# A change to a kernel

A Trainium2 kernel in raw Bass. Each change is traced through the code before it is run; then its result is given, and at the end why.

## The inputs

From the reference program:

~~~python
D_MODEL = 1024
BATCH = 1
SEQ = 2048
DEPTH = 1
MEM_LEN = 256
GLA_HEADS = 4
GLA_DK = D_MODEL // 16
GLA_DV = D_MODEL // 8
GLA_KW = GLA_HEADS * GLA_DK
GLA_WIDTH = GLA_HEADS * GLA_DV
GLA_GATE_RANK = 16
GLA_TAU = 16.0
GLA_CHUNK = 64
CONV_CH = D_MODEL // 4
CONV_WIDTH = 3
XA_HEADS = 4
XA_DH = D_MODEL // 16
XA_WIDTH = XA_HEADS * XA_DH
MIX_WIDTH = GLA_WIDTH + CONV_CH + XA_WIDTH
IN_SIZES = (GLA_KW, GLA_KW, GLA_WIDTH, GLA_WIDTH, GLA_GATE_RANK,
            CONV_CH, CONV_CH, CONV_CH, XA_WIDTH)
IN_COLS = sum(IN_SIZES)
D_FF = 4 * D_MODEL
LN_EPS = 1e-5
RMS_EPS = 1e-6
kernel_name = "hybrid_gla_shortconv_memxattn_deepnorm"
_drawn_inputs = setup_inputs
def setup_inputs(seed: int = 0) -> dict:
    key = jax.random.key(seed)
    ks = jax.random.split(key, 20)
    f32 = jnp.float32
    beta = (8.0 * DEPTH) ** -0.25
    def nrm(k, shape, scale):
        return jax.random.normal(k, shape, f32) * scale
    L = DEPTH
    return {
        "x": jax.random.normal(ks[0], (BATCH, SEQ, D_MODEL), f32),
        "mem": jax.random.normal(ks[1], (BATCH, MEM_LEN, D_MODEL), f32),
        "w_in": nrm(ks[2], (L, D_MODEL, IN_COLS), D_MODEL ** -0.5),
        "w_gate_up": nrm(ks[3], (L, GLA_GATE_RANK, GLA_KW), GLA_GATE_RANK ** -0.5),
        "b_gate": nrm(ks[4], (L, GLA_KW), 0.1),
        "conv_w": nrm(ks[5], (L, CONV_WIDTH, CONV_CH), CONV_WIDTH ** -0.5),
        "gla_norm_g": 1.0 + nrm(ks[6], (L, GLA_DV), 0.02),
        "w_mem_kv": nrm(ks[7], (L, D_MODEL, 2 * XA_WIDTH), D_MODEL ** -0.5),
        "w_out": nrm(ks[8], (L, MIX_WIDTH, D_MODEL), beta * MIX_WIDTH ** -0.5),
        "ln1_g": 1.0 + nrm(ks[9], (L, D_MODEL), 0.02),
        "ln1_b": nrm(ks[10], (L, D_MODEL), 0.02),
        "w_ff1": nrm(ks[11], (L, D_MODEL, D_FF), D_MODEL ** -0.5),
        "w_ff2": nrm(ks[12], (L, D_FF, D_MODEL), beta * D_FF ** -0.5),
        "ln2_g": 1.0 + nrm(ks[13], (L, D_MODEL), 0.02),
        "ln2_b": nrm(ks[14], (L, D_MODEL), 0.02),
    }
def setup_inputs(seed=0):
    import zlib
    import numpy as np
    out = dict(_drawn_inputs(seed))
    spreads = {}
    factors = {'b_gate': 6.1,
     'gla_norm_g': 22.899,
     'ln1_g': 2.734,
     'ln1_b': 2.766,
     'ln2_g': 7.522,
     'ln2_b': 7.883,
     'mem': 3.957,
     'w_mem_kv': 3.886}
    for name, (base, spread) in spreads.items():
        noise = np.random.default_rng([zlib.crc32(name.encode()), seed]).standard_normal(out[name].shape)
        drawn = base * np.exp(spread * noise) if base else spread * noise
        out[name] = __import__('jax').numpy.asarray(drawn.astype(out[name].dtype))
    for name, factor in factors.items():
        out[name] = (out[name] * factor).astype(out[name].dtype)
    return out
~~~

## The kernel

This version passes the check below. Parts that the changes do not touch are left out, as marked.

~~~python
from contextlib import ExitStack
import concourse.bass as bass
from concourse import mybir
F32 = mybir.dt.float32
F32R = mybir.dt.float32r
U8 = mybir.dt.uint8
ALU = mybir.AluOpType
ACT = mybir.ActivationFunctionType
AX_X = mybir.AxisListType.X
P = 128
BLK = 512
CH = 128
# ... lines 13 to 20 left out
RING = 4
# ... lines 22 to 35 left out
def three_products(pe):
    def three(dst, a_hi, a_lo, b_hi, b_lo, first, last, onto=False):
        pe.matmul(dst, a_hi, b_lo, start=first, stop=False, skip_group_check=onto)
        pe.matmul(dst, a_lo, b_hi, start=False, stop=False, skip_group_check=onto)
        return pe.matmul(dst, a_hi, b_hi, start=False, stop=last, skip_group_check=onto)
    return three
def hybrid_layer(nc, x, mem, w_in, w_gate_up, b_gate, conv_w, gla_norm_g, w_mem_kv, w_out,
                 ln1_g, ln1_b, w_ff1, w_ff2, ln2_g, ln2_b, normed, out):
    S, D = x.shape[1], x.shape[2]
    KT = D // P
# ... lines 46 to 64 left out
    def slot_source(j):
        for half, j0 in ((0, J_OUT_A), (1, J_OUT_B)):
            if j0 <= j < j0 + 4:
                k = 2 * K_ORDER[j - j0]
                return wout_v[:, k:k + 2, 512 * half:512 * half + 512]
# ... lines 70 to 72 left out
    with ExitStack() as ctx:
        def sb(name, shape, dt=F32):
            return ctx.enter_context(nc.sbuf_tensor(name, shape, dt))
        def sem(name):
            return ctx.enter_context(nc.semaphore(name))
        raw = sb("raw", [P, RAW, 1024])
        w_hi = sb("w_hi", [P, RING, 1024], F32R)
        w_lo = sb("w_lo", [P, RING, 1024], F32R)
# ... lines 81 to 131 left out
        rows = sb("rows", [P, 4, D])
# ... lines 133 to 172 left out
        main_banks = ctx.enter_context(nc.psum_tensor("main", [P, RING, 512], F32))
        main = [main_banks[:, i, :] for i in range(RING)]
        sc_banks = ctx.enter_context(nc.psum_tensor("sc", [P, 2, 512], F32))
        sc = [sc_banks[:, i, :] for i in range(2)]
# ... lines 177 to 181 left out
        main_free = [sem(f"main_free{i}") for i in range(RING)]
# ... lines 183 to 200 left out
        ff.banks, ff.main_banks, ff.sc_banks = [sc[0], sc[1], ob, aux], main_banks, sc_banks
# ... lines 202 to 207 left out
        ff.w_sum, ff.slot_used = sem("w_sum"), sem("slot_used")
        ff.sem, ff.raw, ff.w_hi, ff.w_lo, ff.ident, ff.eps_ln = sem, raw, w_hi, w_lo, ident, eps_ln
# ... lines 210 to 226 left out
        def turn(t, j):
# ... lines 228 to 278 left out
        def _(pool):
            pool.memset(ident[:, :], 0.0).then_inc(const_step, 1)
            pool.dma_start(rows[:, 2, :], mem[0, 0:P, :]).then_inc(mem_landed[0], 16)
# ... lines 282 to 284 left out
            pool.dma_start(rows[:, 3, :], mem[0, P:2 * P, :]).then_inc(mem_landed[1], 16)
            for j in range(2):
                pool.dma_start(rows[:, j, :], x_rows[P * j:P * j + P, :]).then_inc(x_landed[j], 16)
# ... lines 288 to 290 left out
            for dst, src in ((low_raw, win_v[:, :, COL_LOW:COL_LOW + RANK]),
# ... lines 292 to 295 left out
                with nc.allow_non_contiguous_dma(reason="a few short rows, once"):
                    pool.dma_start(dst, src).then_inc(small_landed, 16)
            for c in range(2):
                with nc.allow_non_contiguous_dma(reason="a few short rows, once"):
# ... lines 300 to 305 left out
            for m in range(2):
                pool.wait_ge(sc_done[0], m + 1)
                pool.wait_ge(sc_done[1], m + 1)
                pool.dma_start(rows[:, 2 + m, :], x_rows[P * (2 + m):P * (3 + m), :]).then_inc(x_landed[2 + m], 16)
            pool.wait_ge(const_step, 2)
            for l, s in enumerate(LEVELS[:6]):
# ... lines 312 to 315 left out
            for l, s in enumerate(LEVELS[:6]):
# ... lines 317 to 322 left out
            def load_rows(t, j, landed):
                pool.nop(nofuse=True)
                pool.dma_start(rows[:, j, :], x_rows[bass.ds(BLK * t + P * j, P), :]).then_inc(landed[j], 16)
# ... lines 326 to 328 left out
            def store_normed(t, j):
                pool.wait_ge(ln_out, 4 * (t - 1) + j + 1)
                pool.nop(nofuse=True)
                pool.dma_start(normed[bass.ds(BLK * (t - 1) + P * j, P), :], rows[:, j, :]).then_inc(stored[j], 16)
# ... lines 333 to 376 left out
        def _(pe):
            three = three_products(pe)
            def transposes(u_sc, j):
                for b in range(2):
                    pe.wait_ge(sc_free[b], u_sc)
                    for k in range(4):
                        src = rows[:, j, P * (4 * b + k):P * (4 * b + k) + P]
                        ins = pe.transpose(sc[b][:, P * k:P * k + P], src, ident[:, :])
                    ins.then_inc(sc_done[b], 1)
            def column_quarter(t, j, q):
                if q == 0:
                    pe.wait_ge(lo_done, slot_n(t, j) + 1)
                    pe.wait_ge(main_free[j % 4], turn(t, j))
                hi = w_hi[:, j % RING, :].rearrange("p (k n) -> p k n", k=KT)
                lo = w_lo[:, j % RING, :].rearrange("p (k n) -> p k n", k=KT)
                for k in (2 * q, 2 * q + 1):
                    ins = three(main[j % 4][:, :], hi[:, k, :], lo[:, k, :], xT_hi[:, k, :], xT_lo[:, k, :],
# ... lines 394 to 399 left out
            def row_piece(t, j0, i, c, a_hi, a_lo, kt0):
# ... lines 401 to 403 left out
                if i == 0:
                    pe.wait_ge(main_free[c], turn(t, j0))
                hi = w_hi[:, j % RING, :].rearrange("p (k n) -> p k n", k=2)
                lo = w_lo[:, j % RING, :].rearrange("p (k n) -> p k n", k=2)
                tok = slice(P * c, P * c + P)
                for k in range(2):
                    ins = three(main[c][:, :], a_hi[:, kt0 + k, tok], a_lo[:, kt0 + k, tok], hi[:, k, :],
                                lo[:, k, :], i == 0 and k == 0, i == 3 and k == 1)
                if i == 3:
                    ins.then_inc(main_done, 1)
                elif c == 3:
# ... lines 415 to 427 left out
            def score(t, hp, c):
                tok = slice(CH * c, CH * c + CH)
# ... lines 430 to 433 left out
                for l in range(7):
                    if l == 0:
                        k_side = kT[:, hp, tok]
                    elif l < 6:
# ... lines 438 to 440 left out
                    for part in range(2 if l < 6 else 1):
                        keys = slice(64 * part, 64 * part + 64)
                        for e in range(2):
                            head = slice(64 * e, 64 * e + 64)
                            ins = pe.matmul(sc[e][keys, 64 * l:64 * l + 64], k_side[head, keys],
                                            q_lev[head, l, 64 * c:64 * c + 64], start=True, stop=True)
                for part in range(2):
                    keys = slice(64 * part, 64 * part + 64)
                    for e in range(2):
                        head = slice(64 * e, 64 * e + 64)
# ... lines 451 to 454 left out
            def attend(t, hp, c):
                tok = slice(CH * c, CH * c + CH)
# ... lines 457 to 460 left out
                if hp == 0:
                    pe.wait_ge(main_free[c], turn(t, J_V) + 1)
# ... lines 463 to 476 left out
            def xattn_score(t, j):
                if j == 0:
                    for i in range(2):
                        pe.wait_ge(main_free[i], turn(t, J_XQ) + 1)
# ... lines 481 to 507 left out
            def mixer_block(t, with_out):
# ... lines 509 to 539 left out
                for j in range(4):
                    xattn_score(t, j)
                    for piece in parts[j][0]:
                        piece()
                    xattn_transpose(t, j)
                    for piece in parts[j][1]:
                        piece()
# ... lines 547 to 589 left out
            for i in range(2):
                pe.wait_ge(lo_done, i + 1)
                for k in range(KT):
                    hi = w_hi[:, i, P * k:P * k + P]
                    lo = w_lo[:, i, P * k:P * k + P]
                    ins = three(main[i][:, 0:M], hi, lo, xT_hi[:, k, 0:M], xT_lo[:, k, 0:M], k == 0, k == KT - 1)
                ins.then_inc(main_done, 1)
            for i in range(2):
                pe.wait_ge(lo_done, 3 + i)
                for m in range(2):
                    for k in range(4):
                        tok = slice(P * m, P * m + P)
                        ins = three(main[2 + m][:, 0:256], xT_hi[:, 4 * i + k, tok], xT_lo[:, 4 * i + k, tok],
                                    w_hi[:, 2 + i, 256 * k:256 * k + 256], w_lo[:, 2 + i, 256 * k:256 * k + 256],
# ... lines 604 to 615 left out
            for piece in range(32):
                half, i, c = piece // 16, piece // 4 % 4, piece % 4
                if half == 0 and c == 0:
                    pe.wait_ge(y_ready, 8 * (NBLK - 1) + K_READY[i])
                row_piece(NBLK, 4 * half, i, c, y_hi, y_lo, 2 * K_ORDER[i])
                if piece in X_PIECES:
                    x_transposes(pe, ff, X_PIECES.index(piece))
        def reuse(eng, t, j):
            if isinstance(t, int) and t == 0 and j < 16:
                if 4 <= j < 8:
                    eng.wait_ge(main_done, j - 3 if j < 6 else 4)
                elif j >= 12:
# ... lines 628 to 630 left out
            group = {0: 0, 8: 1, 16: 2}.get(p - p % 4)
            if isinstance(t, int) and t == NBLK and p >= 4:
                group = 1
            if p < 0 or group is None or p % 4 == 3:
                eng.wait_ge(main_done, slot_n(t, p) + 1)
            else:
                eng.wait_ge(row_used, 9 * t - 6 + 3 * group + p % 4 + 1)
        @block.scalar
        def _(act):
            def split(t, j):
                act.wait_ge(raw_landed[j % RAW], 16 * (raw_turn(t, j) + 1))
                reuse(act, t, j)
                act.activation(w_hi[:, j % RING, :], raw[:, j % RAW, :], ACT.Copy).then_inc(hi_done, 1)
# ... lines 644 to 651 left out
            def gate_in(t, i):
# ... lines 653 to 655 left out
                if i in (2, 5):
                    j = J_H0 if i == 2 else J_H1
                    act.wait_ge(main_free[j % 4], turn(t, j) + 1)
# ... lines 659 to 734 left out
            def normalise(t, c, steps):
# ... lines 736 to 742 left out
                act.activation(rows[:, c, :], rows[:, c, :], ACT.Identity, scale=rstd[:, c:c + 1],
                               bias=nmean[:, c:c + 1]).then_inc(ln_out, 1)
            def mixer_block(t, with_out, steps):
                for j in range(4):
# ... lines 747 to 750 left out
                    elif not with_out and j in (1, 2):
# ... lines 752 to 763 left out
                for j in range(4):
# ... lines 765 to 777 left out
                    elif with_out:
                        next_split(t, J_OUT_B + j - 1)
                    elif j >= 2:
# ... lines 781 to 901 left out
        def _(dve):
            def split(t, j):
                dve.wait_ge(hi_done, slot_n(t, j) + 1)
                dve.tensor_tensor(w_lo[:, j % RING, :], raw[:, j % RAW, :], w_hi[:, j % RING, :].bitcast(F32),
# ... lines 906 to 910 left out
            def xT_part(n, b, j):
                dve.wait_ge(xt_hi_done, n + 1)
                dst = (slice(None), slice(4 * b, 4 * b + 4), slice(P * j, P * j + P))
# ... lines 914 to 926 left out
            def exponents_q(t, hp):
                for l, s in enumerate(LEVELS):
# ... lines 929 to 946 left out
            def decayed(t, hp):
                for j in (J_Q + hp, J_K + hp):
                    dve.wait_ge(main_free[j % 4], turn(t, j) + 1)
                dve.wait_ge(exp_ready, 4 * t + 2 * hp + 1)
                for l, s in enumerate(LEVELS):
# ... lines 952 to 955 left out
                for l, s in enumerate(LEVELS[1:], 1):
# ... lines 957 to 959 left out
            def mask_scores(t, hp, c, steps):
# ... lines 961 to 969 left out
                for l, s in enumerate(LEVELS[:6]):
# ... lines 971 to 980 left out
            def update_state(t, hp, c):
                dve.wait_ge(aux_done, AUX_USES * t + AUX_GLA + AUX_PAIR * hp + 1 + c + 1)
                for e in range(2):
                    r = slice(64 * e, 64 * e + 64)
# ... lines 985 to 1000 left out
            def gated(t, g):
                j, use, i = GATE_TILE[g], (1, 2, 4, 5)[g], (3, 4, 6, 7)[g]
                dve.wait_ge(on_ready, 4 * t + g + 1)
                dve.wait_ge(main_free[j % 4], turn(t, j) + 1)
# ... lines 1005 to 1007 left out
            def conv_input(t, ch, j, steps):
# ... lines 1009 to 1012 left out
                dve.wait_ge(main_free[c_tile % 4], turn(t, c_tile) + 1)
                dve.tensor_tensor(u[:, ch, 2:BLK + 2], gin[:, ch, :], main[j % 4][:, :], ALU.mult
                                  ).then_inc(main_free[j % 4], 1)
            def conv(t, ch, j, steps):
                acc = y_raw[:, ch, :]
                h_tile = J_H0 if ch == 0 else J_H1
                dve.wait_ge(main_free[h_tile % 4], turn(t, h_tile) + 1)
# ... lines 1020 to 1030 left out
            def output_tile(t, j0, half, c):
                tile_done(t, j0 + c)
                if half == 0:
                    dve.wait_ge(res_landed[c], 16 * t)
                dst = rows[:, c, 512 * half:512 * half + 512]
                dve.scalar_tensor_tensor(out=dst, in0=dst, scalar=ALPHA, in1=main[c][:, :],
                                         op0=ALU.mult, op1=ALU.add).then_inc(main_free[c], 1)
            def statistics(t, j0, c, steps):
                dve.wait_ge(main_free[c], turn(t, j0) + 1)
                for i in range(2):
                    steps.mark(dve.bn_stats(stats[:, c, i, :], rows[:, c, 512 * i:512 * i + 512]))
# ... lines 1042 to 1061 left out
            def mixer_block(t, with_out, steps):
                for j in range(4):
# ... lines 1064 to 1067 left out
                    elif not with_out and j in (1, 2):
# ... lines 1069 to 1076 left out
                for j in range(4):
# ... lines 1078 to 1094 left out
                    elif with_out:
                        next_split(t, J_OUT_B + j - 1)
                    elif j >= 2:
# ... lines 1098 to 1214 left out
HALF_CHUNKS, CHUNKS, PRODUCTS = 8, 16, 7
EXPAND_SLOTS = PRODUCTS * CHUNKS
X_OF = (0, 4, 5, 3, 1, 2, 6)
X_STEPS = 8
X_PIECES = (2, 5, 8, 11, 14, 17, 20, 25)
PIECE_USE = (0, 0, 1, 1, 2, 2, 3, 4)
KF = 16
CONTRACT_SLOTS = PRODUCTS * KF
STARTS = (0, 1, 5)
TAIL = 4
TAIL_K = 3
# ... lines 1226 to 1234 left out
def load_x_piece(eng, ff, normed, q, half, at):
    dst = ff.x_piece_of[at][:, :].rearrange("p (k a j n) -> p k a j n", k=2, a=2, j=2)
    quarter, kt = q % 2, q // 2 % 4
    for k in range(2):
        t0 = 1024 * half + 512 * k + 256 * quarter
        for j in range(2):
            src = normed[t0:t0 + 256, 512 * j + P * kt:512 * j + P * kt + P].rearrange("(a p) n -> p a n", p=P)
            eng.dma_start(dst[:, k, :, j, :], src).then_inc(ff.x_piece_landed[at], 16)
def x_transposes(pe, ff, q):
    at = piece_set(q)
    banks = ff.xg_banks[q % 2] if q < X_STEPS else ff.xg_banks[1]
    use = PIECE_USE[q] if q < X_STEPS else q - 3
    src = ff.x_piece_of[at][:, :].rearrange("p (t j n) -> p t j n", t=4, j=2)
    pe.wait_ge(ff.x_piece_landed[at], 64 * (use + 1))
    if q >= X_STEPS:
        pe.wait_ge(ff.x_evac, 2 * q)
    elif q >= 2:
        pe.wait_ge(ff.x_evac, 2 * (q - 1))
    for j in range(2):
        for t in range(4):
            ins = pe.transpose(banks[j][:, P * t:P * t + P], src[:, t, j, :], ff.ident[:, :])
        ins.then_inc(ff.xg_done, 1)
def x_evacuate(act, ff, q):
    at, kt = piece_set(q), q // 2 % 4
    banks = ff.xg_banks[q % 2] if q < X_STEPS else ff.xg_banks[1]
    ops = ff.x_ops_of[at]
    if q > X_STEPS:
        act.wait_ge(ff.xop_stored, 16 * (q - X_STEPS))
    elif q >= 2:
        act.wait_ge(ff.x_lo_done, q if q >= 7 else q - 1)
    for j in range(2):
        act.wait_ge(ff.xg_done, 2 * q + j + 1)
        act.activation(ops[:, 512 * j:512 * j + 512], banks[j][:, :], ACT.Identity,
# ... lines 1268 to 1276 left out
    dve.tensor_tensor(t2, b22, t1, ALU.subtract).then_inc(ff.x_sum, 1)
    dve.wait_ge(ff.x_sum, 4 * q + 3)
    dve.tensor_tensor(t4, b21, t2, ALU.subtract).then_inc(ff.x_sum, 1)
def x_parts(ff, q):
    kt, tok = q // 2, slice(256 * (q % 2), 256 * (q % 2) + 256)
    ops = ff.x_ops_of[piece_set(q)][:, 0:1792].rearrange("p (o n) -> p o n", o=7)
    return ops, ff.x_hi[:, kt, :, tok], ff.x_lo[:, kt, :, tok]
def x_high(act, ff, q):
    ops, hi, lo = x_parts(ff, q)
    act.wait_ge(ff.x_sum, 4 * q + 4)
    if q >= 6:
        act.wait_ge(ff.x_lo_done, 6)
    act.activation(hi, ops, ACT.Copy).then_inc(ff.x_hi_done, 1)
def x_low(dve, ff, q):
    ops, hi, lo = x_parts(ff, q)
    dve.wait_ge(ff.x_hi_done, q + 1)
    dve.tensor_tensor(lo, ops, hi.bitcast(F32), ALU.subtract).then_inc(ff.x_lo_done, 1)
def slot_tile(ff, m):
    if m >= EXPAND_SLOTS:
        return ff.w_raw[(m - EXPAND_SLOTS) % 4]
    return (ff.w_raw[0], ff.s14[:, :], ff.s2[:, :], ff.s14[:, :], ff.w_raw[1], ff.w_raw[2], ff.w_raw[3])[m % PRODUCTS]
def slot_high(act, ff, m):
    n, chunk, o = ff.first_slot + m, m // PRODUCTS, m % PRODUCTS
    if m >= EXPAND_SLOTS:
        s = m - EXPAND_SLOTS
        act.wait_ge(ff.fb_landed[s % 4], 32 * (s // 4 + 1))
    elif o in (0, 5, 6):
        b = {0: 0, 5: 2, 6: 3}[o]
        act.wait_ge(ff.w1_landed[b], 16 * (chunk + 1))
    else:
        act.wait_ge(ff.w_sum, 4 * chunk + o)
    if m < 3:
        act.wait_ge(ff.row_used, ROWS_USED_B + m)
    elif m == 3:
        act.wait_ge(ff.main_done, ff.first_slot)
    else:
        act.wait_ge(ff.slot_used, m - 3)
    act.activation(ff.w_hi[:, n % RING, :], slot_tile(ff, m), ACT.Copy).then_inc(ff.hi_done, 1)
def slot_sum(dve, ff, m):
    chunk, o = m // PRODUCTS, m % PRODUCTS
    b11, b21, b12, b22 = ff.w_raw
    s14, s2 = ff.s14[:, :], ff.s2[:, :]
    if o == 1:
        dve.wait_ge(ff.w1_landed[1], 16 * (chunk + 1))
        dve.wait_ge(ff.w1_landed[3], 16 * (chunk + 1))
        dve.tensor_tensor(s14, b21, b22, ALU.add).then_inc(ff.w_sum, 1)
    elif o == 2:
        if chunk == 0:
            dve.wait_ge(ff.row_used, ROWS_USED_B + 1)
        dve.wait_ge(ff.w1_landed[0], 16 * (chunk + 1))
        dve.wait_ge(ff.w_sum, 4 * chunk + 1)
        dve.tensor_tensor(s2, s14, b11, ALU.subtract).then_inc(ff.w_sum, 1)
    elif o == 3:
        dve.wait_ge(ff.w1_landed[2], 16 * (chunk + 1))
        dve.wait_ge(ff.w_sum, 4 * chunk + 2)
        dve.tensor_tensor(s14, b12, s2, ALU.subtract).then_inc(ff.w_sum, 1)
    elif o == 4:
        dve.tensor_tensor(b21, b11, b21, ALU.subtract).then_inc(ff.w_sum, 1)
def slot_low(dve, ff, m):
    n = ff.first_slot + m
    dve.wait_ge(ff.hi_done, n + 1)
    dve.tensor_tensor(ff.w_lo[:, n % RING, :], slot_tile(ff, m), ff.w_hi[:, n % RING, :].bitcast(F32), ALU.subtract
                      ).then_inc(ff.lo_done, 1)
def feed_forward(nc, block, ff, w1_v, w2_rows, normed, out_rows, ln1_g, ln1_b, ln2_g, ln2_b, HALF, NT):
    sem, acc = ff.sem, ff.acc
    w_hi, w_lo, eps_ln = ff.w_hi, ff.w_lo, ff.eps_ln
    g1_row, b1_row, g2_row, b2_row = ff.g1_row, ff.b1_row, ff.g2_row, ff.b2_row
    stats, mvar, rstd, nmean = ff.stats, ff.mvar, ff.rstd, ff.nmean
    z11, z22, z12, z21 = ff.z11, ff.z22, ff.z12, ff.z21
    h_s1, h_s2, h_s4 = ff.h_s1, ff.h_s2, ff.h_s4
    slot_used, lo_done, w_sum = ff.slot_used, ff.lo_done, ff.w_sum
    FIRST = ff.first_slot
    snap_done, z_done, z21_read = sem("snap_done"), sem("z_done"), sem("z21_read")
    relu_step, h_ready, hs_ready = sem("relu_step"), sem("h_ready"), sem("hs_ready")
    h_stored = [sem(f"h_stored{i}") for i in range(PRODUCTS)]
    ff.xop_stored = sem("xop_stored")
    x_back = [sem(f"x_back{i}") for i in range(3)]
    x_back_hi, x_back_lo = sem("x_back_hi"), sem("x_back_lo")
    t_landed, t_step, t_stored = sem("t_landed"), sem("t_step"), sem("t_stored")
    ff.fb_landed = [sem(f"fb_landed{i}") for i in range(4)]
# ... lines 1357 to 1363 stand in the diff
    tail_step, tail_ready, tail_stored = sem("tail_step"), sem("tail_ready"), sem("tail_stored")
    pairs = [ff.sc_banks, ff.main_banks[:, 0:2, :]]
    groups = [ff.banks, ff.main]
    h_tile = [z11, h_s1, h_s2, h_s4, z12, z21, z22]
    X_BACK = [ff.x_piece_of[0][:, :], ff.x_ops[:, 0:1024], ff.x_ops[:, 1024:2048]]
    STATS_ORDER = [0, 1, 2, 3, 4, 5, 6, 7]
    INIT_ORDER = ([(c, 0) for c in range(4)] + [(c, 1) for c in range(4, 8)]
                  + [(c, 1) for c in range(4)] + [(c, 0) for c in range(4, 8)])
    def back_tile(r):
        at, o = (slice(2 * (r % 2), 2 * (r % 2) + 2), X_OF[r // 2])
        raw = X_BACK[r % 3].rearrange("p (k n) -> p k n", k=2)
        return raw, ff.x_hi[:, at, o, :], ff.x_lo[:, at, o, :]
    def acc_tile(hf, p, t):
        c = t if p in (0, 2, 3, 5) else 4 + t
        d = 0 if p in (0, 5, 6) else 1
        return c, d, acc[hf][:, c, 512 * d:512 * d + 512]
    def product_done(hf, p):
        return EXPAND_SLOTS + CONTRACT_SLOTS * hf + KF * (p + 1)
    @block.sync
    def _(sp):
        def store(chunk, p):
            dst = ff.h_dram[chunk // HALF_CHUNKS, p, 2 * (chunk % HALF_CHUNKS):2 * (chunk % HALF_CHUNKS) + 2, :, :]
            sp.dma_start(dst.rearrange("f p n -> p f n"), h_tile[p][:, :, :]).then_inc(h_stored[p], 16)
        def load(hf, p, k):
            s = CONTRACT_SLOTS * hf + KF * p + k
            if s < 4:
                sp.wait_ge(lo_done, FIRST + EXPAND_SLOTS - 2 + max(s - 1, 0))
            else:
                sp.wait_ge(lo_done, FIRST + EXPAND_SLOTS + s - 3)
            dst, landed = ff.w_raw[s % 4], ff.fb_landed[s % 4]
            sp.dma_start(dst[:, 0:512], ff.h_dram[hf, p, k, :, :]).then_inc(landed, 16)
            row = 512 * (k // 2) + P * (k % 2)
            if p in (1, 2, 4, 6):
                t = {1: 0, 2: 1, 4: 2, 6: 3}[p]
                if hf == 0:
                    sp.wait_ge(t_stored, 64 * (k + 1))
                src = ff.t_dram[t, k, :, :]
            else:
                j, d = {0: (0, 0), 3: (1, 1), 5: (1, 0)}[p]
                src = w2_rows[row + 256 * j:row + 256 * j + P, 512 * d:512 * d + 512]
            sp.dma_start(dst[:, 512:1024], src).then_inc(landed, 16)
        for chunk in range(CHUNKS):
            if chunk > 0:
                sp.wait_ge(h_ready, 4 * chunk)
                store(chunk - 1, 5)
                sp.wait_ge(hs_ready, 4 * chunk)
                store(chunk - 1, 3)
            if chunk + 1 < CHUNKS:
                sp.wait_ge(lo_done, FIRST + PRODUCTS * chunk + 5)
                for b in range(2):
                    sp.dma_start(w1_block(ff.w_raw[b]), w1_source(w1_v, chunk + 1, b)).then_inc(ff.w1_landed[b], 16)
                for b in range(2, 4):
                    sp.wait_ge(lo_done, FIRST + PRODUCTS * chunk + 4 + b)
                    sp.dma_start(w1_block(ff.w_raw[b]), w1_source(w1_v, chunk + 1, b)).then_inc(ff.w1_landed[b], 16)
            else:
                for p in range(PRODUCTS):
                    sp.wait_ge(h_stored[p], 16 * HALF_CHUNKS)
                for k in range(4):
                    load(0, 0, k)
            ahead = chunk == CHUNKS - 1
            if ahead:
                load(0, 0, 4)
            sp.wait_ge(h_ready, 4 * chunk + 2)
            store(chunk, 6)
            if ahead:
                load(0, 0, 5)
            sp.wait_ge(hs_ready, 4 * chunk + 1)
            store(chunk, 1)
            sp.wait_ge(h_ready, 4 * chunk + 3)
            store(chunk, 0)
            if ahead:
                load(0, 0, 6)
            sp.wait_ge(hs_ready, 4 * chunk + 2)
            store(chunk, 2)
            sp.wait_ge(hs_ready, 4 * chunk + 3)
            store(chunk, 4)
            if ahead:
                load(0, 0, 7)
        sp.wait_ge(h_ready, 4 * CHUNKS)
        store(CHUNKS - 1, 5)
        sp.wait_ge(hs_ready, 4 * CHUNKS)
        store(CHUNKS - 1, 3)
        for hf in range(2):
# ... lines 1447 to 1449 left out
            for p in range(PRODUCTS):
                for k in range(KF):
# ... lines 1452 to 1454 left out
        for i, c in enumerate(range(TAIL, NT)):
# ... lines 1456 to 1459 left out
    def _(pool):
        for chunk in range(HALF_CHUNKS):
# ... lines 1462 to 1465 left out
            kt, tok = chunk // 2, slice(256 * (chunk % 2), 256 * (chunk % 2) + 256)
# ... lines 1467 to 1479 left out
        for k in range(KF):
# ... lines 1481 to 1500 left out
        def load_acc(hf, c, slots):
            pool.wait_ge(slot_used, EXPAND_SLOTS + slots)
            pool.dma_start(acc[hf][:, c, :], normed[HALF * hf + P * c:HALF * hf + P * c + P, :]
                           ).then_inc(acc_landed[hf][c], 16)
        pool.wait_ge(slot_used, EXPAND_SLOTS + 3)
# ... lines 1506 to 1508 left out
            load_acc(0, c, 4 + c)
        pool.wait_ge(row_landed, 16 * 2)
        for row in (g1_row, b1_row):
            pool.tensor_scalar(row[:, :], row[:, :], ALPHA, None, ALU.mult).then_inc(row_scaled, 1)
        pool.wait_ge(row_scaled, 2)
        def init(hf):
            for i, (c, d) in enumerate(INIT_ORDER):
                if hf == 0 and i < 4:
                    load_acc(0, 4 + i, 8 + i)
                cols = slice(512 * d, 512 * d + 512)
                pool.wait_ge(acc_landed[hf][c], 16)
                pool.tensor_tensor(acc[hf][:, c, cols], acc[hf][:, c, cols], g1_row[:, cols], ALU.mult
                                   ).then_inc(init_step, 1)
                pool.wait_ge(init_step, 16 * hf + i + 1)
                pool.tensor_tensor(acc[hf][:, c, cols], acc[hf][:, c, cols], b1_row[:, cols], ALU.add
                                   ).then_inc(init_done, 1)
        def finish(hf, c):
            n = NT * hf + c + 1
            pool.wait_ge(ln_out, n)
            pool.tensor_tensor(acc[hf][:, c, :], acc[hf][:, c, :], g2_row[:, :], ALU.mult).then_inc(scale_step, 1)
            pool.wait_ge(scale_step, n)
            pool.tensor_tensor(acc[hf][:, c, :], acc[hf][:, c, :], b2_row[:, :], ALU.add).then_inc(out_ready, 1)
            pool.wait_ge(out_ready, n)
            pool.dma_start(out_rows[HALF * hf + P * c:HALF * hf + P * c + P, :], acc[hf][:, c, :]
                           ).then_inc(out_stored[c], 16)
        init(0)
        for c in range(NT):
            load_acc(1, c, 2 * KF + 2 * c)
        load_row(g2_row, ln2_g)
        load_row(b2_row, ln2_b)
        init(1)
        pool.wait_ge(row_landed, 16 * 4)
        for c in range(NT):
            finish(0, c)
        for c in range(TAIL):
            finish(1, c)
        for c in range(NT):
            pool.wait_ge(out_stored[c], 32 if c < TAIL else 16)
    @block.tensor
    def _(pe):
        three = three_products(pe)
        def expand(chunk):
            a, b = pairs[chunk % 2], pairs[1 - chunk % 2]
            for o in range(PRODUCTS):
                m = PRODUCTS * chunk + o
                n = FIRST + m
                on = b if o in (1, 3, 5) else a
                pe.wait_ge(lo_done, n + 1)
                if m == 0:
                    pe.wait_ge(ff.x_lo_done, X_STEPS)
                if chunk == HALF_CHUNKS:
                    pe.wait_ge(x_back_lo, 2 * o + 2)
                if o == 0 and chunk > 0:
                    pe.wait_ge(z_done, 3 * chunk)
                elif o == 1 and chunk == 0:
                    pe.wait_ge(ff.main_free[0], FIRST // 4)
                    pe.wait_ge(ff.main_free[1], FIRST // 4)
                elif o == 1:
                    pe.wait_ge(z21_read, chunk)
                elif o in (2, 3, 4):
                    pe.wait_ge(snap_done, 3 * chunk + o - 1)
                elif o in (5, 6):
                    pe.wait_ge(z_done, 3 * chunk + o - 4)
                hi = w_hi[:, n % RING, :].rearrange("p (k n) -> p k n", k=4)
                lo = w_lo[:, n % RING, :].rearrange("p (k n) -> p k n", k=4)
                for f in range(2):
                    cols = slice(P * f, P * f + P)
                    for kt in range(4):
                        ins = three(on[:, f, :], hi[:, kt, cols], lo[:, kt, cols],
                                    ff.x_hi[:, kt, X_OF[o], :], ff.x_lo[:, kt, X_OF[o], :],
                                    o in STARTS and kt == 0, kt == 3, onto=o not in STARTS)
                ins.then_inc(slot_used, 1)
                if o == 1 and chunk in (1, 2):
                    x_transposes(pe, ff, x_late_step(chunk) - 1)
                elif o == 4 and chunk < HALF_CHUNKS - 2:
                    x_transposes(pe, ff, x_late_step(chunk))
        def piece(hf, p, k, t):
            n = FIRST + EXPAND_SLOTS + CONTRACT_SLOTS * hf + KF * p + k
            bank = groups[(hf + p) % 2 if p < 6 else hf][t]
            tok = slice(P * t, P * t + P)
# ... lines 1589 to 1594 stand in the diff
            elif hf == 0 and p == 1:
                pe.wait_ge(z21_read, CHUNKS)
                pe.wait_ge(ff.main_free[2], FIRST // 4)
                pe.wait_ge(ff.main_free[3], FIRST // 4)
            else:
                pe.wait_ge(fo_free, 4 * (PRODUCTS * hf + p - 1))
            for k in range(KF):
                n = FIRST + EXPAND_SLOTS + CONTRACT_SLOTS * hf + KF * p + k
# ... lines 1603 to 1611 stand in the diff
            for p in range(PRODUCTS):
# ... lines 1613 to 1619 stand in the diff
        def snapshot(chunk, i, src):
            tile, kept = ((z11, h_stored[0]), (z22, h_stored[6]), (z12, h_stored[4]))[i]
            act.wait_ge(slot_used, PRODUCTS * chunk + i + 1)
            if chunk == 0:
                if i > 0:
                    act.wait_ge(ff.stored[i], 16 * (HALF_CHUNKS // 2))
            else:
                act.wait_ge(kept, 16 * chunk)
                act.wait_ge(hs_ready, 4 * chunk - 1)
            act.activation(tile[:, :, :], src[:, :, :], ACT.Copy).then_inc(snap_done, 1)
        def squared(chunk, i, tile):
            act.wait_ge(z_done, 3 * chunk + i + 1)
            act.activation(tile[:, :, :], tile[:, :, :], ACT.Relu).then_inc(relu_step, 1)
            act.wait_ge(relu_step, 3 * chunk + i + 1)
            act.activation(tile[:, :, :], tile[:, :, :], ACT.Square).then_inc(h_ready, 1)
        def x_back_high(r):
            raw, hi, lo = back_tile(r)
            act.wait_ge(x_back[r % 3], 16 * (r // 3 + 1))
            act.wait_ge(slot_used, PRODUCTS * (HALF_CHUNKS - 1) + r // 2 + 1)
            act.activation(hi, raw, ACT.Copy).then_inc(x_back_hi, 1)
        def normalise(hf, c):
            act.wait_ge(ln_stats, NT * hf + c + 1)
            act.activation(rstd[:, c:c + 1], mvar[:, c, 1:2], ACT.Ln, bias=eps_ln[:, :]).then_inc(ln_step, 1)
            act.wait_ge(ln_step, 3 * (NT * hf + c) + 1)
            act.activation(rstd[:, c:c + 1], rstd[:, c:c + 1], ACT.Exp, scale=-0.5).then_inc(ln_step, 1)
            act.wait_ge(ln_step, 3 * (NT * hf + c) + 2)
            act.activation(nmean[:, c:c + 1], nmean[:, c:c + 1], ACT.Copy, scale=rstd[:, c:c + 1]
                           ).then_inc(ln_step, 1)
            act.wait_ge(ln_step, 3 * (NT * hf + c) + 3)
            act.activation(acc[hf][:, c, :], acc[hf][:, c, :], ACT.Identity, scale=rstd[:, c:c + 1],
                           bias=nmean[:, c:c + 1]).then_inc(ln_out, 1)
        for chunk in range(CHUNKS):
            a, b = pairs[chunk % 2], pairs[1 - chunk % 2]
            m = PRODUCTS * chunk + 4
            last = chunk == HALF_CHUNKS - 1
            def back(k):
                if last:
                    x_back_high(2 * k)
                    x_back_high(2 * k + 1)
            snapshot(chunk, 0, a)
            slot_high(act, ff, m)
            if chunk == 0:
                ff.normalise_rows()
            back(0)
            snapshot(chunk, 1, b)
            slot_high(act, ff, m + 1)
            back(1)
            if chunk in (1, 2):
                x_evacuate(act, ff, x_late_step(chunk) - 1)
            snapshot(chunk, 2, a)
            slot_high(act, ff, m + 2)
            back(2)
            slot_high(act, ff, m + 3)
            squared(chunk, 0, z12)
            back(3)
            slot_high(act, ff, m + 4)
            squared(chunk, 1, z22)
            back(4)
            slot_high(act, ff, m + 5)
            squared(chunk, 2, z11)
            if chunk < HALF_CHUNKS - 2:
                x_evacuate(act, ff, x_late_step(chunk))
            back(5)
            act.wait_ge(slot_used, PRODUCTS * chunk + 7)
            if chunk == 0:
                act.wait_ge(ff.stored[3], 16 * (HALF_CHUNKS // 2))
            else:
                act.wait_ge(h_stored[5], 16 * chunk)
                act.wait_ge(hs_ready, 4 * chunk)
            act.activation(z21[:, :, :], a[:, :, :], ACT.Relu).then_inc(z21_read, 1)
            slot_high(act, ff, m + 6)
            act.wait_ge(z21_read, chunk + 1)
            act.activation(z21[:, :, :], z21[:, :, :], ACT.Square).then_inc(h_ready, 1)
            back(6)
        for hf in range(2):
            for p in range(PRODUCTS):
                for k in range(KF):
                    s = CONTRACT_SLOTS * hf + KF * p + k
                    if s + 4 < 2 * CONTRACT_SLOTS:
                        slot_high(act, ff, EXPAND_SLOTS + s + 4)
# ... lines 1700 to 1706 left out
    def _(dve):
        stats_steps = 0
        def half_statistics(hf, c, d, n):
            nonlocal stats_steps
            dve.wait_ge(fo_free, n)
# ... lines 1712 to 1724 left out
        def completed(chunk, i, src, tile):
            dve.wait_ge(slot_used, PRODUCTS * chunk + 4 + i)
# ... lines 1727 to 1731 left out
        def x_back_low(r):
            raw, hi, lo = back_tile(r)
            dve.wait_ge(x_back_hi, r + 1)
            dve.tensor_tensor(lo, raw, hi.bitcast(F32), ALU.subtract).then_inc(x_back_lo, 1)
# ... lines 1736 to 1740 left out
        def add(hf, p, t):
            c, d, dst = acc_tile(hf, p, t)
            dve.wait_ge(init_done, 16 * hf + INIT_ORDER.index((c, d)) + 1)
            if p in (3, 4, 5):
                dve.wait_ge(fo_free, 4 * (PRODUCTS * hf + p) - 4 * (1 if p == 3 else 3 if p == 4 else 5) + t + 1)
            bank = groups[(hf + p) % 2 if p < 6 else hf][t]
            dve.tensor_tensor(dst, dst, bank[:, :], ALU.add).then_inc(fo_free, 1)
        for chunk in range(CHUNKS):
            a, b = pairs[chunk % 2], pairs[1 - chunk % 2]
            m = PRODUCTS * chunk + 4
            last = chunk == HALF_CHUNKS - 1
            def low(i):
                slot_low(dve, ff, m + i)
                if last:
# ... lines 1755 to 1766 left out
            if m + 4 < EXPAND_SLOTS:
# ... lines 1768 to 1770 left out
            if m + 5 < EXPAND_SLOTS:
# ... lines 1772 to 1777 left out
            if m + 6 < EXPAND_SLOTS:
# ... lines 1779 to 1788 left out
        for hf in range(2):
            for p in range(PRODUCTS):
                for k in range(KF):
                    s = CONTRACT_SLOTS * hf + KF * p + k
                    if k == 0 and s > 0:
                        h0, p0 = (hf, p - 1) if p else (hf - 1, 6)
                        dve.wait_ge(slot_used, product_done(h0, p0))
                        for t in range(4):
                            add(h0, p0, t)
                    if s + 4 < 2 * CONTRACT_SLOTS:
                        slot_low(dve, ff, EXPAND_SLOTS + s + 4)
# ... lines 1800 to 1806 left out
        for t in range(4):
            dve.wait_ge(fo_last, t + 1)
# ... lines 1809 to 1812 left out
        for i, c in enumerate(range(TAIL, NT)):
# ... lines 1814 to 1819 left out
def kernel(**inputs):
# ... lines 1821 to 1831 left out
    B, S, D = inputs["x"].shape
# ... lines 1833 to 1837 left out
~~~

## The check

Each version is built for the chip and then run in the instruction-level simulator with its race detector on. The run must end, and the outputs must be finite and agree with the reference within bounds. A version can fail by a data race, a semaphore race, a deadlock, NaN or inf, wrong values, a read of memory that it has not written, or a refusal by the build. The simulator fills memory that was never written with NaN and refuses most reads of bytes that still belong to an earlier tile.

## Change 1, to the kernel above

~~~diff
--- before.py
+++ after.py
@@ -1357,7 +1357,7 @@
     acc_landed = [[sem(f"acc_landed{hf}_{c}") for c in range(NT)] for hf in range(2)]
     row_landed, row_scaled, init_step, init_done = (
         sem("row_landed"), sem("row_scaled"), sem("init_step"), sem("init_done"))
-    fo_free, fo_last = sem("fo_free"), sem("fo_last")
+    fo_free, fo_last, half_done = sem("fo_free"), sem("fo_last"), sem("half_done")
     out_stored = [sem(f"out_stored{c}") for c in range(NT)]
     stats_step, ln_stats, ln_step, ln_out = sem("f_stats_step"), sem("f_ln_stats"), sem("f_ln_step"), sem("f_ln_out")
     scale_step, out_ready = sem("scale_step"), sem("out_ready")
@@ -1589,6 +1589,23 @@
             return three(bank[:, :], w_hi[:, n % RING, tok], w_lo[:, n % RING, tok],
                          w_hi[:, n % RING, 512:1024], w_lo[:, n % RING, 512:1024],
                          p in STARTS and k == 0, k == KF - 1, onto=p not in STARTS)
+        def half_rows(hf, p, k, turn, i):
+            s = CONTRACT_SLOTS * hf + KF * p + k
+            n, group = FIRST + EXPAND_SLOTS + s, 4 * s + 2 * turn + i
+            banks = groups[(hf + p) % 2 if p < 6 else hf]
+            hi, lo = w_hi[:, n % RING, :], w_lo[:, n % RING, :]
+            first, last = p in STARTS and k == 0 and turn == 0, k == KF - 1 and turn == 1
+            if group > 1:
+                pe.wait_ge(half_done, 2 * (group - 1))
+            for j, (a, b) in enumerate(((hi, lo), (lo, hi), (hi, hi))):
+                for half in range(2):
+                    rows, at = slice(64 * half, 64 * half + 64), 2 * ((half + turn) % 2) + i
+                    ins = pe.matmul(banks[at][:, :], a[rows, P * at:P * at + P], b[rows, 512:1024],
+                                    start=first and j == 0, stop=last and j == 2, skip_group_check=p not in STARTS)
+                    if j == 2:
+                        ins.then_inc(half_done, 1)
+                    elif s > 0 and turn == 0 and i == 1 and j == 0 and half == 0:
+                        ins.then_inc(slot_used, 1)
         def contract(hf, p):
             if hf == 0 and p == 0:
                 pe.wait_ge(z_done, 3 * CHUNKS)
@@ -1603,9 +1620,9 @@
                 pe.wait_ge(lo_done, n + 1)
                 if hf == 1 and p == 6 and k >= KF - TAIL_K:
                     continue
-                for t in range(4):
-                    ins = piece(hf, p, k, t)
-                ins.then_inc(slot_used, 1)
+                for turn in range(2):
+                    for i in range(2):
+                        half_rows(hf, p, k, turn, i)
         for chunk in range(CHUNKS):
             expand(chunk)
         for hf in range(2):
@@ -1613,7 +1630,11 @@
                 contract(hf, p)
         for t in range(4):
             for k in range(KF - TAIL_K, KF):
+                if t == 0 and k == KF - TAIL_K:
+                    pe.wait_ge(half_done, 8 * (2 * CONTRACT_SLOTS - TAIL_K))
                 ins = piece(1, 6, k, t)
+                if t == 0 and k == KF - TAIL_K:
+                    ins.then_inc(slot_used, 1)
             ins.then_inc(fo_last, 1)
     @block.scalar
     def _(act):
~~~

### Trace

1. Hunks in order.
 - `half_done` is a new semaphore.
 - `half_rows(hf, p, k, turn, i)` is new. It issues six matmuls with a 64-row contraction into banks `2*((half+turn)%2)+i` of `groups[...]`, and touches `w_hi`, `w_lo`, `half_done` and `slot_used`.
 - `contract` replaces four `piece` calls and `ins.then_inc(slot_used, 1)` with four `half_rows` calls.
 - The tail gains one wait on `half_done` and one `slot_used` increment at t=0, k=13.

2. Coverage of the product. At turn 0, half 0 (rows 0-63) goes to bank i and half 1 (rows 64-127) goes to bank 2+i. At turn 1, half 0 goes to 2+i and half 1 to i. Over i = 0, 1 each of the four banks gets both row halves, each with hi·lo, lo·hi and hi·hi. The stationary slice `a[rows, P*at:P*at + P]` follows the bank index, as `tok` did in `piece`. The moving slice is still columns 512:1024. The sum is the same apart from rounding order.

3. Flags. `first` needs turn 0 and k = 0, and start also needs j = 0. For p = 0, bank 0 is started by half 0 of group 0 and bank 2 by half 1 of the same group; group 1 starts banks 1 and 3. Each bank is started exactly once, before turn 1 adds to it. No two accumulations share a bank, so the clearing of a whole bank's bits hurts nothing. `last` falls at turn 1, j = 2, once per bank. For p outside `STARTS` the skip flag matches the old `onto`.

4. Operands. Both operands start at partition 0 or 64 with 64 rows, and the output is 128 partitions by 512 fp32, one bank. `score` already slices operands at `head = slice(64 * e, 64 * e + 64)`. Their dtypes there are not shown. The Trainium skill derives the row tile from the start partition and permits 0/32/64/96.

5. Do two row tiles meet in one bank? The PSUM page says that different row tiles may not write one bank at the same time, so queue order alone is insufficient. By group number 4s+2·turn+i:
 - g0: tile 0 in bank 0, tile 64 in bank 2.
 - g1: banks 1 and 3.
 - g2: tile 0 in bank 2, tile 64 in bank 0.
 - g3: banks 3 and 1.
 - g4 (next slot): tile 0 in bank 0, tile 64 in bank 2.
 Conflicting groups are two apart. g2 waits for `2 * (group - 1)` = 2, all of g0's increments; g3 waits for 4 (g0, g1); g4 waits for 6 (g0 to g2). Neighbouring groups differ in i and hence in banks. At a middle slot s = 50, g200 waits 398, which is groups 0..198, so g198 has ended.

6. Could that wait be met by the wrong increments? Before g2, the queue also holds g1, whose half 0 could add one if it finished ahead of g0's half 1. The Trainium skill's tensor engine page states that concurrent MATMULs in different row groups complete in exact program order, start and end alike. The first 2(g-1) increments are then exactly those of groups 0..g-2. All are posted by one engine. This rests on that order and is the subtlest point.

7. `slot_used`. It now rises at slot s > 0 on the first matmul of group 4s+1. That matmul follows a wait for 2·4s = 8s, so groups 0..4s-1 are complete, which is all of slot s-1. After `expand` the count is 112; after slot s's increment it is 112+s, meaning slots 0..s-1 are used. Readers keep the old meaning, merely later. The increment lands no earlier than the reads it reports.

8. Does the delay close a cycle with the splitter? `slot_high` for m = 112+s+4 waits for `m - 3` = 112+s+1, posted in slot s+1. PE reaches slot s+1 with `lo_done` for s+1, made three iterations earlier. For s = 0, slots 1 to 3 are split on expand's counts 110, 111 and 112. The ring advances.

9. Does it close a cycle with DVE? At s = 16 DVE waits for `product_done(0, 0)` = 128, posted in slot 16's group 1. Slot 16 was lowered at DVE iteration 12, before this wait. Entering product 1, PE needs `z21_read` and `main_free`, neither from add(0). Entering product p generally needs `fo_free` 4(7hf+p-1), the adds through p-2, and add(p-2) was released in slot one of p-1. The hf = 1, p = 0 entry needs 24, adds 0..5; add 5 waits for 112+96, posted in the first slot of product 6. No cycle appears. The `fo_free` waits inside `add` concern only earlier adds.

10. Bank reuse against DVE. Product p+1 uses the other group of banks: hf 0 gives 0,1,0,1,0,1,0 and hf 1 gives 1,0,1,0,1,0,1. While add(p) reads one set, PE writes the other, and p+2 waits for add(p). The first groups, g0 and g1, lack a `half_done` wait, but `z_done` at 48 covers the last expansion use of the `sc` banks. `ob` and `aux` were last transposed into during early chunks.

11. Pool waits. `load_acc` at 112+4..11 and 112+32..46 is delayed by part of a slot. add(0) needs `init_done` long after those counts are reachable, and `load_acc(1, ...)` needs at most slot 46, while its users start at product 7. No cycle appears here either.

12. Last trip. Slots 221..223 are skipped, so `half_rows` last runs at s = 220: 221·8 = 1768 increments. The tail waits for 8·(224-3) = 1768, exact. `slot_used` gets 220 increments plus one in the tail, 221 as before. Slot 223's split waits for 112+220, posted in slot 220, so the skipped `lo_done` waits pass before the tail. The tail's full-row `piece` follows every half product and can meet none in a bank. `fo_last` is unchanged.

13. Names. Local `rows` and `at` shadow nothing used in `feed_forward`. One more semaphore is added; the full number cannot be formed from the printed lines, though the printed lists lie under the 256 on the core, of which some are reserved. Left-out ACT and DVE lines in the contraction may wait on `slot_used`; its counts keep their meaning.

14. Weighing. No fault follows from the counts. The riskiest access is turn 1's row tile adding into the bank the other row tile just wrote, closed by `pe.wait_ge(half_done, 2 * (group - 1))` together with in-order completion. The residual risk is a checker that treats row-tile completions as unordered, or a refusal concerning the 64-row operands. The forecast is a pass.

Verdict before the run: it passes the check (chance of passing: 79 in 100).

### Result

The version passed the check. It also gave the right result on a Trainium2 chip.

## Why change 1 passed

A near version failed with a data race:

~~~text
PsumBankConflict: PSUM bank conflict (core 0): PE WRITE(sc) and the earlier PE WRITE(sc) both use PSUM bank 5, partitions 0-31, and nothing orders them: the earlier instruction is PE instruction #7342 and engine PE is only synchronized with PE instructions through #7312. PSUM collision: two Tensor Engine matmuls from different row tiles (stationary operands at SBUF partitions 64 and 0, tiling mode 64x128) write the same PSUM bank quadrant (partitions 0-127 and 0-127) without ordering. The PE array runs different row tiles of one tiling mode concurrently; on trn2 this is NRT error 1004 (PSUM_COLLISION) at 4 or more fp32 columns per matmul and silently wrong sums at 1-2 columns.
[cut]
~~~

From that version to this one:

~~~diff
--- before.py
+++ after.py
@@ -1358,5 +1358,5 @@
     row_landed, row_scaled, init_step, init_done = (
         sem("row_landed"), sem("row_scaled"), sem("init_step"), sem("init_done"))
-    fo_free, fo_last = sem("fo_free"), sem("fo_last")
+    fo_free, fo_last, half_done = sem("fo_free"), sem("fo_last"), sem("half_done")
     out_stored = [sem(f"out_stored{c}") for c in range(NT)]
     stats_step, ln_stats, ln_step, ln_out = sem("f_stats_step"), sem("f_ln_stats"), sem("f_ln_step"), sem("f_ln_out")
@@ -1590,17 +1590,21 @@
                          w_hi[:, n % RING, 512:1024], w_lo[:, n % RING, 512:1024],
                          p in STARTS and k == 0, k == KF - 1, onto=p not in STARTS)
-        def two_pieces(hf, p, k, t):
-            n = FIRST + EXPAND_SLOTS + CONTRACT_SLOTS * hf + KF * p + k
+        def half_rows(hf, p, k, turn, i):
+            s = CONTRACT_SLOTS * hf + KF * p + k
+            n, group = FIRST + EXPAND_SLOTS + s, 4 * s + 2 * turn + i
             banks = groups[(hf + p) % 2 if p < 6 else hf]
             hi, lo = w_hi[:, n % RING, :], w_lo[:, n % RING, :]
-            first, last, onto = p in STARTS and k == 0, k == KF - 1, p not in STARTS
-            for turn in range(2):
-                for i, (a, b) in enumerate(((hi, lo), (lo, hi), (hi, hi))):
-                    for half in range(2):
-                        rows, at = slice(64 * half, 64 * half + 64), t + (half + turn) % 2
-                        ins = pe.matmul(banks[at][:, :], a[rows, P * at:P * at + P], b[rows, 512:1024],
-                                        start=first and turn == 0 and i == 0, stop=last and turn == 1 and i == 2,
-                                        skip_group_check=onto)
-            return ins
+            first, last = p in STARTS and k == 0 and turn == 0, k == KF - 1 and turn == 1
+            if group > 1:
+                pe.wait_ge(half_done, 2 * (group - 1))
+            for j, (a, b) in enumerate(((hi, lo), (lo, hi), (hi, hi))):
+                for half in range(2):
+                    rows, at = slice(64 * half, 64 * half + 64), 2 * ((half + turn) % 2) + i
+                    ins = pe.matmul(banks[at][:, :], a[rows, P * at:P * at + P], b[rows, 512:1024],
+                                    start=first and j == 0, stop=last and j == 2, skip_group_check=p not in STARTS)
+                    if j == 2:
+                        ins.then_inc(half_done, 1)
+                    elif s > 0 and turn == 0 and i == 1 and j == 0 and half == 0:
+                        ins.then_inc(slot_used, 1)
         def contract(hf, p):
             if hf == 0 and p == 0:
@@ -1617,7 +1621,7 @@
                 if hf == 1 and p == 6 and k >= KF - TAIL_K:
                     continue
-                for t in (0, 2):
-                    ins = two_pieces(hf, p, k, t)
-                ins.then_inc(slot_used, 1)
+                for turn in range(2):
+                    for i in range(2):
+                        half_rows(hf, p, k, turn, i)
         for chunk in range(CHUNKS):
             expand(chunk)
@@ -1627,5 +1631,9 @@
         for t in range(4):
             for k in range(KF - TAIL_K, KF):
+                if t == 0 and k == KF - TAIL_K:
+                    pe.wait_ge(half_done, 8 * (2 * CONTRACT_SLOTS - TAIL_K))
                 ins = piece(1, 6, k, t)
+                if t == 0 and k == KF - TAIL_K:
+                    ins.then_inc(slot_used, 1)
             ins.then_inc(fo_last, 1)
     @block.scalar
~~~

The easiest break is two row tiles adding into one PSUM bank. In `half_rows`, turn 0 sends rows 0-63 to bank `i` and rows 64-127 to bank `2 + i`; turn 1 swaps them. The PSUM page and the message both say that different row tiles of one tiling mode may not write the same bank together, so issue order on PE is not enough.

`pe.wait_ge(half_done, 2 * (group - 1))` keeps it right. Groups that share banks with swapped tiles are two apart. Group 2 waits for 2, both increments of group 0, and group 4 waits for 6, groups 0 to 2. Adjacent groups use different banks, so one group may stay in flight. The tensor engine page's in-order matmul completion makes a count on one semaphore stand for all earlier groups.

The near version's `two_pieces` swapped tiles between `t` and `t + 1` with no wait. Its message names operands at partitions 64 and 0, `sc` bank 5, and PE instruction #7342 with PE synchronized only through #7312. The pair is likely turn 0's rows 64-127 and turn 1's rows 0-63 in `banks[1]`.

Before the full-row tail, a wait for 8·(224−3) = 1768 covers every half-row product. The kernel also gave the right result on a Trainium2 chip.

The trace in hindsight. The forecast was right. Step 5 decided it, with step 6 supplying the completion order. The counts recompute: group 200 waits for 398, slot 16's early increment reaches 128, and 221 slots give 1768 increments, equal to the tail wait. The result settles the residual doubts of step 14: the 64-row operands were accepted, and the checker took the waits as ordering the row tiles. Step 10's statement about `ob` and `aux` rested on left-out lines, since the definition of `ff.xg_banks` is not printed. Step 13's view of the semaphore total was an estimate, and it left the unprinted `slot_used` waits open; the pass closes both for this version.

To carry over. When a matmul is split into row tiles that accumulate into shared PSUM banks, list tile and bank for each group and check that a completion wait or an explicit drain stands between any two different row tiles of one tiling mode in one bank quadrant.
